# A change to a kernel

A Trainium2 kernel in raw Bass. Each change is traced through the code before it is run; then its result is given, and at the end why.

## The inputs

From the reference program:

~~~python
D_MODEL = 1024
BATCH = 1
SEQ = 1024
DEPTH = 2
N_HEADS = 16
HEAD_DIM = 64
ROPE_THETA = 10000.0
RMS_EPS = 1e-6
NEG_INF = -1e30
BIG = 1e30
NSA_KV_GROUPS = 2
CMP_BLOCK = 32
CMP_STRIDE = 16
CMP_HIDDEN = 256
SEL_BLOCK = 64
SEL_TOP_N = 16
WINDOW = 512
NSA_Q_BLOCK = 32
DSA_KV_RANK = 256
IDX_HEADS = 8
IDX_DIM = 64
DSA_TOP_K_MAX = 256
DSA_Q_BLOCK = 128
D_FF = 2816
CONV_WIDTH = 3
NSA_Q_W = N_HEADS * HEAD_DIM
NSA_KV_W = NSA_KV_GROUPS * HEAD_DIM
NSA_IN_W = NSA_Q_W + 6 * NSA_KV_W + 3 * N_HEADS
DSA_IN_W = N_HEADS * HEAD_DIM + DSA_KV_RANK + IDX_HEADS * IDX_DIM + IDX_DIM + IDX_HEADS
N_NSA = (DEPTH + 1) // 2
N_DSA = DEPTH // 2
kernel_name = "hybrid_nsa_dsa_convffn_trunk"
_drawn_inputs = setup_inputs
def setup_inputs(seed: int = 0) -> dict:
    key = jax.random.key(seed)
    ks = jax.random.split(key, 20)
    dh = HEAD_DIM
    def nrm(k, shape, scale):
        return jax.random.normal(k, shape, dtype=jnp.float32) * scale
    return {
        "x": nrm(ks[0], (BATCH, SEQ, D_MODEL), 1.0),
        "norm_g": 1.0 + nrm(ks[1], (DEPTH, 4, D_MODEL), 0.02),
        "nsa_w_in": nrm(ks[2], (N_NSA, D_MODEL, NSA_IN_W), D_MODEL ** -0.5),
        "nsa_cmp_pe_k": nrm(ks[3], (N_NSA, CMP_BLOCK, dh), 0.1),
        "nsa_cmp_w1_k": nrm(ks[4], (N_NSA, CMP_BLOCK * dh, CMP_HIDDEN), (CMP_BLOCK * dh) ** -0.5),
        "nsa_cmp_w2_k": nrm(ks[5], (N_NSA, CMP_HIDDEN, dh), CMP_HIDDEN ** -0.5),
        "nsa_cmp_pe_v": nrm(ks[6], (N_NSA, CMP_BLOCK, dh), 0.1),
        "nsa_cmp_w1_v": nrm(ks[7], (N_NSA, CMP_BLOCK * dh, CMP_HIDDEN), (CMP_BLOCK * dh) ** -0.5),
        "nsa_cmp_w2_v": nrm(ks[8], (N_NSA, CMP_HIDDEN, dh), CMP_HIDDEN ** -0.5),
        "nsa_w_out": nrm(ks[9], (N_NSA, N_HEADS * dh, D_MODEL), (N_HEADS * dh) ** -0.5),
        "dsa_w_in": nrm(ks[10], (N_DSA, D_MODEL, DSA_IN_W), D_MODEL ** -0.5),
        "dsa_kv_norm": 1.0 + nrm(ks[11], (N_DSA, DSA_KV_RANK), 0.02),
        "dsa_w_uk": nrm(ks[12], (N_DSA, DSA_KV_RANK, dh), DSA_KV_RANK ** -0.5),
        "dsa_w_uv": nrm(ks[13], (N_DSA, DSA_KV_RANK, dh), DSA_KV_RANK ** -0.5),
        "dsa_w_out": nrm(ks[14], (N_DSA, N_HEADS * dh, D_MODEL), (N_HEADS * dh) ** -0.5),
        "ffn_w_up": nrm(ks[15], (DEPTH, D_MODEL, 2 * D_FF), D_MODEL ** -0.5),
        "ffn_conv_w": nrm(ks[16], (DEPTH, CONV_WIDTH, 2 * D_FF), CONV_WIDTH ** -0.5),
        "ffn_conv_b": nrm(ks[17], (DEPTH, 2 * D_FF), 0.02),
        "ffn_w_down": nrm(ks[18], (DEPTH, D_FF, D_MODEL), D_FF ** -0.5),
    }
def setup_inputs(seed=0):
    import zlib
    import numpy as np
    out = dict(_drawn_inputs(seed))
    spreads = {}
    factors = {'nsa_cmp_pe_k': 2.682, 'dsa_kv_norm': 4.97}
    for name, (base, spread) in spreads.items():
        noise = np.random.default_rng([zlib.crc32(name.encode()), seed]).standard_normal(out[name].shape)
        drawn = base * np.exp(spread * noise) if base else spread * noise
        out[name] = __import__('jax').numpy.asarray(drawn.astype(out[name].dtype))
    for name, factor in factors.items():
        out[name] = (out[name] * factor).astype(out[name].dtype)
    return out
~~~

## The kernel

This version passes the check below. Parts that the changes do not touch are left out, as marked.

~~~python
import concourse.bass as bass
from concourse import mybir
from collections import namedtuple
from contextlib import ExitStack
F32 = mybir.dt.float32
F32R = mybir.dt.float32r
BF16 = mybir.dt.bfloat16
I32 = mybir.dt.int32
I16 = mybir.dt.int16
U16 = mybir.dt.uint16
ALU = mybir.AluOpType
ACT = mybir.ActivationFunctionType
AX = mybir.AxisListType
P = 128
T = 1024
D = 1024
DT = D // P
HALF = 512
QT = T // P
# ... lines 20 to 24 left out
HALF_GROUPS = CT_FF // 2
GROUPS = 2 * HALF_GROUPS
# ... lines 27 to 30 left out
MASKED = -1e30
# ... lines 32 to 182 left out
def trunk(nc, A, out):
    ctx = ExitStack()
    with ctx:
        def semaphore(name):
            return ctx.enter_context(nc.semaphore(name))
# ... lines 188 to 195 left out
        IDENT = sb("IDENT", [P, P], F32)
        ONES = sb("ONES", [P, P], F32)
        EPSC = sb("EPSC", [P, 1], F32)
# ... lines 199 to 201 left out
        XT = [sb("XT_a", [P, DT, T], F32, scope)]
        XN = sb("XN", [P, QT, D], F32, scope)
        SQ = [sb("SQ_a", [P, 2, DT, HALF], F32, scope)]
        RT = [sb("RT_a", [P, 2, HALF], F32, scope)]
# ... lines 206 to 247 left out
        Y = []
        FF = []
        for tag in ("b", "c"):
# ... lines 251 to 265 left out
            XO = sb("XO_" + tag, [P, 8, HALF], F32, inner)
# ... lines 267 to 314 left out
        PS = ctx.enter_context(nc.psum_tensor("PS", [P, 8, HALF], F32))
        def bank(b):
            return PS[:, b, :]
# ... lines 318 to 364 left out
        def load(sp, info, src, shape=None, it=0):
# ... lines 366 to 371 left out
        def split(pool, info, it=0, after=False):
# ... lines 373 to 380 left out
            nc.gpsimd.tensor_scalar(WH[:, s, :], WR[:, r, :], 1.0, 0.0, ALU.mult,
                                    ALU.add).then_inc(w_hi, 1)
# ... lines 383 to 412 left out
        def g_col(layer, which, dt):
            n = (layer * 4 + which) * DT + dt
            return COLS[:, n:n + 1]
# ... lines 416 to 425 left out
        n_sq, n_acc, n_sum, n_root, n_rec, n_y, n_x, n_h, n_hh, n_hl = (
            [semaphore(f"n_{what}{hf}") for hf in range(2)]
# ... lines 428 to 430 left out
        gains = {(0, "pre"): (0, 0)}
# ... lines 432 to 437 left out
        def pass_no(site, kind):
            return 0 if site == 0 else 2 * site - (1 if kind == "post" else 0)
        def tokens(hf):
            return slice(hf * HALF, (hf + 1) * HALF)
        def normalized(engine, hf, site):
            engine.wait_ge(n_hl[hf], 8 * (site + 1))
        def residual(engine, hf, site):
            engine.wait_ge(n_x[hf], 8 * site)
        def summed(site, kind, dt):
            return 7 * (pass_no(site, kind) - 1) + max(dt, 1)
        def post_square_act(act, site, hf, dt, src):
            b = site_buf[site]
            if dt >= 2:
                act.wait_ge(n_acc[hf], summed(site, "post", dt - 2))
            elif hf == 1:
                act.wait_ge(n_acc[0], summed(site, "post", dt + 6))
            nc.scalar.activation(SQ[b][:, dt % 2, :], src, ACT.Square).then_inc(n_sq[hf], 1)
        def pre_square_act(act, site, hf, dt):
            b = site_buf[site]
            act.wait_ge(n_x[hf], 8 * (site - 1) + dt + 1)
            if dt >= 3:
                act.wait_ge(n_acc[hf], summed(site, "pre", dt - 3))
# ... lines 460 to 463 left out
            nc.scalar.activation(SQ[b][:, 2 + dt % 3, :], XT[b][:, dt, tokens(hf)],
                                 ACT.Square).then_inc(n_sq[hf], 1)
        def root_act(act, site, kind, hf):
            act.wait_ge(n_sum[hf], pass_no(site, kind) + 1)
            nc.scalar.activation(RT[site_buf[site]][:, hf, :], bank(7), ACT.Sqrt, bias=EPSC[:, 0:1],
                                 scale=1.0 / D).then_inc(n_root[hf], 1)
# ... lines 470 to 473 left out
        def sum_dve(dve, site, kind, hf, dt):
            b, k = site_buf[site], pass_no(site, kind)
            slot = (lambda x: x % 2) if kind == "post" else (lambda x: 2 + x % 3)
            dve.wait_ge(n_sq[hf], 8 * k + dt + 1)
            first = SQ[b][:, slot(0), :] if dt == 1 else RT[b][:, hf, :]
            if dt >= 2:
                dve.wait_ge(n_acc[hf], summed(site, kind, dt - 1))
            nc.vector.tensor_tensor(RT[b][:, hf, :], first, SQ[b][:, slot(dt), :],
                                    ALU.add).then_inc(n_acc[hf], 1)
        def reciprocal_dve(dve, site, kind, hf):
            k, r = pass_no(site, kind), RT[site_buf[site]][:, hf, :]
            dve.wait_ge(n_root[hf], k + 1)
            nc.vector.reciprocal(r, r).then_inc(n_rec[hf], 1)
            dve.wait_ge(n_rec[hf], k + 1)
        def post_apply_dve(dve, site, hf, d0, d1):
            b = site_buf[site]
            if d0 == 0 and site in (1, 3):
                dve.wait_ge(restored, 16 * (1 if site == 1 else 2))
            for x in range(d0, d1 + 1):
                if x < d1:
                    y = Y[b - 1][:, x, tokens(hf)]
                    nc.vector.scalar_tensor_tensor(
                        out=y, in0=y, scalar=g_col(*gains[site, "post"], x), in1=RT[b][:, hf, :],
                        op0=ALU.mult, op1=ALU.mult).then_inc(n_y[hf], 1)
                if x > d0:
                    x_old = XT[b][:, x - 1, tokens(hf)]
                    dve.wait_ge(n_y[hf], 8 * (site - 1) + x)
                    nc.vector.tensor_tensor(x_old, x_old, Y[b - 1][:, x - 1, tokens(hf)],
                                            ALU.add).then_inc(n_x[hf], 1)
        def pre_apply_dve(dve, site, hf, dt):
# ... lines 504 to 506 left out
            nc.vector.scalar_tensor_tensor(
                out=SQ[b][:, 2 + dt % 3, :], in0=XT[b][:, dt, tokens(hf)],
                scalar=g_col(*gains[site, "pre"], dt), in1=RT[b][:, hf, :], op0=ALU.mult,
                op1=ALU.mult).then_inc(n_h[hf], 1)
# ... lines 511 to 515 left out
        def stat_pe(pe, site, kind, hf):
            b, k = site_buf[site], pass_no(site, kind)
            if (site, kind, hf) != (1, "post", 0):
                before = {("post", 0): (1, k - 1), ("pre", 0): (0, k - 1),
                          ("post", 1): (0, k + 1), ("pre", 1): (1, k - 1)}[kind, hf]
                if site == 4 and hf == 1:
                    before = (0, k)
                pe.wait_ge(n_root[before[0]], before[1] + 1)
            pe.wait_ge(n_acc[hf], summed(site, kind, 7))
            nc.tensor.matmul(bank(7), ONES[:, :], RT[b][:, hf, :], start=True,
                             stop=True).then_inc(n_sum[hf], 1)
        def first_norm_act(act):
            for hf in range(2):
                for dt in range(DT):
                    nc.scalar.activation(SQ[0][:, hf, dt, :], XT[0][:, dt, tokens(hf)],
                                         ACT.Square).then_inc(n_sq[hf], 1)
            for hf in range(2):
                act.wait_ge(n_sum[hf], 1)
                nc.scalar.activation(RT[0][:, hf, :], bank(6 + hf), ACT.Sqrt, bias=EPSC[:, 0:1],
                                     scale=1.0 / D).then_inc(n_root[hf], 1)
# ... lines 536 to 539 left out
        def first_norm_dve(dve):
            for hf in range(2):
                reciprocal_dve(dve, 0, "pre", hf)
                for dt in range(DT):
                    nc.vector.scalar_tensor_tensor(
                        out=SQ[0][:, hf, dt, :], in0=XT[0][:, dt, tokens(hf)],
                        scalar=g_col(0, 0, dt), in1=RT[0][:, hf, :], op0=ALU.mult,
                        op1=ALU.mult).then_inc(n_h[hf], 1)
# ... lines 548 to 553 left out
        def first_norm_pe(pe):
            for hf in range(2):
                for dt in range(DT):
                    pe.wait_ge(n_sq[hf], dt + 1)
                    last = nc.tensor.matmul(bank(6 + hf), ONES[:, :], SQ[0][:, hf, dt, :],
                                            start=dt == 0, stop=dt == DT - 1)
                last.then_inc(n_sum[hf], 1)
        a_rot, a_t1, a_t2, a_qf, a_qhi, a_qlo, a_ready, a_pk, a_md, a_mc, a_me, a_ex, a_pv, a_ov = (
            semaphore("a_" + x) for x in ("rot", "t1", "t2", "qf", "qhi", "qlo", "ready", "pk", "md",
                                          "mc", "me", "ex", "pv", "ov"))
        a_rc, a_rr, a_tm, a_tt, a_hh, a_hl, a_zero = (
            semaphore("a_" + x) for x in ("rc", "rr", "tm", "tt", "hh", "hl", "zero"))
# ... lines 566 to 604 left out
        def rotate_act(dst, src, scale=1.0):
            for q in range(4):
                o = 32 * (q ^ 1)
                last = nc.scalar.activation(dst[32 * q:32 * q + 32, :], src[o:o + 32, :], ACT.Copy,
                                            scale=scale)
# ... lines 610 to 692 left out
        def ring_pe(pe, a, step):
            for y in a.plan.ring_at.get(step, ()):
# ... lines 695 to 705 left out
                else:
                    pe.wait_ge(a_md, a.md0 + a.plan.total[x])
                    pe.wait_ge(a_mc, a.mc0 + a.plan.extra[x])
                    nc.tensor.transpose(PS[:, ring_bank(a, y), 0:P], a.B["NM"][:, x % 2, :],
                                        IDENT[:, :]).then_inc(a_pk, 1)
# ... lines 711 to 849 left out
        def peak_dve(dve, a, y, x):
# ... lines 851 to 856 left out
            if p.kind == "cmp":
# ... lines 858 to 862 left out
                nc.vector.tensor_tensor(dst, src, mask, ALU.add).then_inc(a_md, 1)
# ... lines 864 to 893 left out
        def sums_dve(dve, a, rb):
# ... lines 895 to 897 left out
            if a.nb == 1:
                nc.vector.reciprocal(R5, R4).then_inc(a_rr, 1)
                return
            nc.vector.reciprocal(R4, R4).then_inc(a_rc, 1)
# ... lines 902 to 904 left out
            nc.vector.tensor_tensor(R5, R4, a.B["G4"][:, hf, gate:gate + 4:3, :],
                                    ALU.mult).then_inc(a_rr, 1)
        def apply_dve(dve, a, rb):
            slot, r, b = rb % a.ns, rb // a.nb, rb % a.nb
            T, TMP = a.B["T"][:, r % 2, :], a.B["TMP"][:, :]
# ... lines 910 to 914 left out
            nc.vector.tensor_tensor(T if b == 0 else TMP, a.B["OP"][:, slot, :], a.B["RB"][:, slot, :],
                                    ALU.mult).then_inc(a_tm, 1)
            if b:
                dve.wait_ge(a_tm, a.rb0 + rb + 1)
                nc.vector.tensor_tensor(T, T, TMP, ALU.add).then_inc(a_tt, 1)
# ... lines 920 to 959 left out
        def attention_sp(sp, a, wout, layer_no):
# ... lines 961 to 1005 left out
            sp.dma_start(XT[layer_no + 1][:, :, :], x_save).then_inc(restored, 16)
# ... lines 1007 to 1027 left out
        def outproj_act(act, a, n):
            site = 2 * n + 1
            squares, highs = {1: (0, 3), 2: (3, 6), 3: (6, 8)}, {6: (0, 3), 7: (3, 8)}
            for k in range(2 * DT):
# ... lines 1032 to 1036 left out
                nc.scalar.activation(Y[n][:, m, tokens(hf)], bank(k % 4), ACT.Copy).then_inc(out_ev, 1)
# ... lines 1038 to 1088 left out
        class Ffn:
            def __init__(self, tag):
                self.up, self.dn = up_mm, down_mm
                self.zero = semaphore(tag + "_zero")
                self.ue = semaphore(tag + "_ue")
# ... lines 1094 to 1099 left out
                self.da = semaphore(tag + "_da")
# ... lines 1101 to 1131 left out
        def down_pe(pe, n, g):
# ... lines 1133 to 1136 left out
            for m in range(DT):
                x = DT * gg + m
                if x >= 3:
                    pe.wait_ge(f.da, x - 2)
# ... lines 1141 to 1145 left out
        def ffn_pe(pe, n):
            up_pe(pe, n, 0)
            for g in range(GROUPS):
                if g + 1 < GROUPS:
                    up_pe(pe, n, g + 1)
                if g in STAT_POST:
                    stat_pe(pe, step_site(n, g), "post", STAT_POST[g])
                if g in STAT_PRE and (step_site(n, g), "pre") in gains:
                    stat_pe(pe, step_site(n, g), "pre", STAT_PRE[g])
# ... lines 1155 to 1160 left out
        def up_act(act, n, g):
            gg, B = GROUPS * n + g, FF[n]
            hf = g // HALF_GROUPS
            for c in range(2):
                ch = 2 * (g % HALF_GROUPS) + c
                for vg in range(2):
# ... lines 1167 to 1175 left out
                    if hf == 0:
                        nc.scalar.activation(halo, PS[:, t, HALF - 2:HALF], ACT.Copy)
# ... lines 1178 to 1180 left out
                    nc.scalar.activation(C[:, c, :], bank(t), ACT.Identity, bias=tap(n, 3, ch, vg),
                                         scale=tap(n, 2, ch, vg)).then_inc(f.ue, 1)
# ... lines 1183 to 1190 left out
        def convolve_dve(dve, n, g, t):
            gg, B = GROUPS * n + g, FF[n]
# ... lines 1193 to 1197 left out
            nc.vector.scalar_tensor_tensor(
                out=C, in0=B["U"][:, vg, 1:1 + HALF], scalar=tap(n, 1, ch, vg), in1=C,
                op0=ALU.mult, op1=ALU.add).then_inc(f.ce, 1)
            dve.wait_ge(f.ce, q + 1)
            nc.vector.scalar_tensor_tensor(
                out=C, in0=B["U"][:, vg, 0:HALF], scalar=tap(n, 0, ch, vg), in1=C,
                op0=ALU.mult, op1=ALU.add).then_inc(f.cv, 1)
            if ffn_place(g) + t + 3 < TILES:
                low_split_dve(dve, ffn_tile(n, ffn_place(g) + t + 3))
        def hidden_dve(dve, n, g, c):
            gg, B = GROUPS * n + g, FF[n]
            dve.wait_ge(f.gl, 2 * gg + c + 1)
            nc.vector.tensor_tensor(B["CV"][:, c, :], B["CV"][:, c, :], B["CG"][:, c, :],
                                    ALU.mult).then_inc(f.mu, 1)
        def hidden_low_dve(dve, n, g, c):
            gg, B = GROUPS * n + g, FF[n]
# ... lines 1214 to 1219 left out
        def down_dve(dve, n, g, m0, m1):
            gg, hf = GROUPS * n + g, g // HALF_GROUPS
            for m in range(m0, m1):
                x = DT * gg + m
                y = Y[n][:, m, tokens(hf)]
                dve.wait_ge(f.dn, x + 1)
                if g % HALF_GROUPS == 0:
                    nc.vector.tensor_copy(y, bank(4 + x % 3)).then_inc(f.da, 1)
                else:
                    nc.vector.tensor_tensor(y, bank(4 + x % 3), y, ALU.add).then_inc(f.da, 1)
        def ffn_act(act, n):
            base = GROUPS * n
            act.wait_ge(f.zero, n + 1)
            up_act(act, n, 0)
            for g in range(GROUPS):
                if g + 1 < GROUPS:
# ... lines 1236 to 1241 left out
                if g == 11:
                    for dt in range(DT):
                        act.wait_ge(f.da, DT * (base + 10) + dt + 1)
                        post_square_act(act, site, 0, dt, Y[n][:, dt, tokens(0)])
                if g in STAT_POST:
                    root_act(act, site, "post", STAT_POST[g])
                if n == 1 and 14 <= g < 22:
                    first_outputs_act(act, g - 14)
                if (site, "pre") not in gains:
# ... lines 1251 to 1254 left out
                if g in STAT_PRE:
                    root_act(act, site, "pre", STAT_PRE[g])
                if g in HIGHS:
                    hf, d0, d1 = HIGHS[g]
                    for dt in range(d0, d1):
                        high_act(act, site, hf, dt)
# ... lines 1261 to 1268 stand in the diff
                for dt in range(DT):
                    high_act(act, 2, 1, dt)
        def ffn_dve(dve, n):
            B = FF[n]
            nc.vector.memset(B["U"][:, :, 0:2], 0.0).then_inc(f.zero, 1)
# ... lines 1274 to 1283 left out
            for g in range(GROUPS):
                if g + 1 < GROUPS:
# ... lines 1286 to 1294 left out
                else:
                    for m in range(DT + 2):
                        if m < DT:
                            down_dve(dve, n, g, m, m + 1)
                        if m >= 3:
                            sum_dve(dve, 2 * n + 2, "post", 1, m - 2)
                    break
                site = step_site(n, g)
                if g == 11:
                    for dt in range(1, DT):
                        sum_dve(dve, site, "post", 0, dt)
                if g in (0, 12):
                    reciprocal_dve(dve, site, "post", STAT_POST[g])
                    post_apply_dve(dve, site, STAT_POST[g], 0, 4)
                if g in (1, 13):
                    post_apply_dve(dve, site, STAT_POST[g - 1], 4, DT)
                if (site, "pre") not in gains:
                    continue
                if g in (2, 14):
                    for dt in range(1, DT):
                        sum_dve(dve, site, "pre", 1 if g == 2 else 0, dt)
                if g in STAT_PRE:
                    reciprocal_dve(dve, site, "pre", STAT_PRE[g])
                if g in HIGHS:
                    hf, d0, d1 = HIGHS[g]
                    for dt in range(d0, d1):
                        low_dve(dve, site, hf, dt)
                if g in APPLIES:
# ... lines 1323 to 1331 stand in the diff
                for dt in range(DT + 1):
                    if dt < DT:
# ... lines 1334 to 1346 stand in the diff
            wd = A["ffn_w_down"][n].rearrange("(c p) n -> c p n", p=P)
            for kind, g, c in ffn_order():
                tile = 2 * (g % HALF_GROUPS)
                if kind == "up":
                    col = (tile + c // 2) * P + (c % 2) * DFF
                    load(sp, p["up"][g][c], wu[:, :, col:col + P], DT)
# ... lines 1353 to 1374 left out
        def prep0_sp(sp):
# ... lines 1376 to 1389 left out
            for kv, name in enumerate(("nsa_cmp_w2_k", "nsa_cmp_w2_v")):
                sp.dma_start(N["W2F"][:, kv, :, :],
                             A[name][0].rearrange("(a p) d -> p a d", p=P)).then_inc(S["w2"], 16)
            for kv, name in enumerate(("nsa_cmp_w1_k", "nsa_cmp_w1_v")):
# ... lines 1394 to 1405 left out
            for hf in range(2):
                sp.dma_start(N["G4"][:, hf, :, :],
                             gate_save[:, tokens(hf)].rearrange("g (p j) -> p g j", j=4)
# ... lines 1409 to 1420 left out
        def prep0_pool(pool):
# ... lines 1422 to 1424 left out
            for k in range(ROUNDS):
                pool.wait_ge(a_rot, a.q0 + k + 1)
                rot = N["ROTQ"][:, k % 2, :]
                nc.gpsimd.tensor_tensor(rot, rot, N["SIN"][:, tokens(k % 2)],
                                        ALU.mult).then_inc(a_t2, 1)
# ... lines 1430 to 1433 left out
        def prep0_pe(pe):
            S, a = sem0, A0
            def value_transposes(v):
# ... lines 1437 to 1440 left out
                for blk in range(4):
                    last = nc.tensor.transpose(PS[:, 4 + v % 2, blk * P:(blk + 1) * P],
                                               N["VT"][:, v % 2, blk * P:(blk + 1) * P], IDENT[:, :])
# ... lines 1444 to 1455 left out
            for q in range(8):
# ... lines 1457 to 1462 left out
                for st in range(4):
                    for ht in range(2):
                        c = st * 256 + ht * P
                        last = product(PS[:, 2 * kv + ht, 0:P], WH[:, info["split"], c:c + P],
# ... lines 1467 to 1499 left out
        def prep0_act(act):
# ... lines 1501 to 1506 left out
            for u in range(15):
                if u < 14:
# ... lines 1509 to 1541 left out
                    else:
                        act.wait_ge(S["vtr"], 3 + hf)
                        nc.scalar.activation(N["VT"][64:128, hf, :], src[64:128, :], ACT.Exp,
                                             scale=-1.0).then_inc(S["ev"], 1)
# ... lines 1546 to 1580 left out
            rotate_act(N["ROT"][:, 0:P], PS[:, 4, 0:P]).then_inc(S["c2ev"], 1)
# ... lines 1582 to 1609 left out
        def prep0_dve(dve):
# ... lines 1611 to 1640 left out
            for u in range(15):
                if u < 14 and u // 2 in KEY_TILES:
# ... lines 1643 to 1649 left out
                    nc.vector.tensor_tensor(QF[:, :], QF[:, :], ROT[:, :], ALU.add).then_inc(S["rope"], 1)
# ... lines 1651 to 1660 left out
            for q in range(8):
# ... lines 1662 to 1668 left out
                if q in (2, 3):
# ... lines 1670 to 1673 left out
                    nc.vector.reciprocal(gate, gate).then_inc(S["vdone"], 1)
# ... lines 1675 to 1698 left out
            nc.vector.tensor_tensor(QF, QF, ROT, ALU.add).then_inc(S["rope"], 1)
# ... lines 1700 to 1704 left out
            for k in range(ROUNDS + 1):
# ... lines 1706 to 1711 left out
                if k < ROUNDS:
# ... lines 1713 to 1715 left out
                    nc.vector.scalar_tensor_tensor(out=N["QFQ"][:, k % 2, :], in0=bank(6 + k % 2),
                                                   scalar=0.125, in1=N["COS"][:, tokens(k % 2)],
                                                   op0=ALU.mult, op1=ALU.mult).then_inc(a_t1, 1)
# ... lines 1719 to 1726 left out
                if k < ROUNDS:
                    dve.wait_ge(a_t1, a.q0 + k + 1)
                    dve.wait_ge(a_t2, a.q0 + k + 1)
                    nc.vector.tensor_tensor(N["QFQ"][:, k % 2, :], N["QFQ"][:, k % 2, :],
                                            N["ROTQ"][:, k % 2, :], ALU.add).then_inc(a_qf, 1)
        prep0 = dict(sp_loads=prep0_loads, sp=prep0_sp, pool=prep0_pool, pe=prep0_pe, act=prep0_act,
                     dve=prep0_dve)
        sem1 = {name: semaphore("k1_" + name) for name in (
# ... lines 1735 to 1759 left out
        def late_queries_pool(pool, m):
# ... lines 1761 to 1765 left out
            nc.gpsimd.tensor_tensor(value, value, M["LC"][:, :], ALU.mult).then_inc(a_t1, 1)
            nc.gpsimd.tensor_tensor(turned, turned, M["LS"][:, :], ALU.mult).then_inc(a_t2, 1)
            pool.wait_ge(a_t1, a.q0 + e + 1)
            pool.wait_ge(a_t2, a.q0 + e + 1)
            nc.gpsimd.tensor_tensor(value, value, turned, ALU.add).then_inc(a_qf, 1)
# ... lines 1771 to 1835 left out
        def prep1_pool(pool):
# ... lines 1837 to 1840 left out
            for m in range(PAIRS):
                pool.wait_ge(S["turn0"], 64 * (m + 1))
                nc.gpsimd.tensor_tensor(QUERY, QUERY, M["COS"][:, 0:HALF], ALU.mult).then_inc(a_t1, 1)
                nc.gpsimd.tensor_tensor(TURNED, TURNED, M["SIN"][:, 0:HALF], ALU.mult).then_inc(a_t2, 1)
                pool.wait_ge(a_t1, a.q0 + m + 1)
                pool.wait_ge(a_t2, a.q0 + m + 1)
                nc.gpsimd.tensor_tensor(QUERY, QUERY, TURNED, ALU.add).then_inc(a_qf, 1)
# ... lines 1848 to 1857 left out
        def latent_units_pe(pe, x0, x1):
            S = sem1
            for x in range(x0, x1):
                j, hf = LATENT_UNITS[x]
                pe.wait_ge(w_split, L1["c"][j]["n"] + 1)
                if x == 6:
                    pe.wait_ge(S["rot"], 1)
                    pe.wait_ge(S["t1"], 1)
                elif x >= 4:
                    pe.wait_ge(S["ev"], (1, 2, 0, 3)[x - 4])
                for k in range(DT):
                    pe.wait_ge(n_hl[hf], 8 * 2 + k + 1)
                    last = project(bank(x % 4), L1["c"][j], hf, k, k + 1)
                last.then_inc(k1_mm, 1)
# ... lines 1872 to 1961 left out
        def prep1_act(act):
            S, a = sem1, A1
            QF, ROT = M["QF"], M["ROT"]
            def turn(c, src, w, scale=1.0):
                if c:
                    act.wait_ge(S["rope"], c)
                rotate_act(ROT[:, 0:w], src, scale).then_inc(S["rot"], 1)
# ... lines 1969 to 2007 left out
            for x, (j, hf) in enumerate(LATENT_UNITS):
# ... lines 2009 to 2025 left out
                if x == 6:
                    for hf in range(2):
                        act.wait_ge(S["sum"], hf + 1)
                        nc.scalar.activation(M["E1"][:, tokens(hf)], bank(6 + hf), ACT.Sqrt,
                                             bias=EPSC[:, 0:1], scale=1.0 / 256).then_inc(S["root"], 1)
# ... lines 2031 to 2069 left out
            def query_step(m, step):
                if step < 2:
# ... lines 2072 to 2078 left out
                    nc.scalar.activation(dst, bank(4 + k % 4), ACT.Copy, scale=0.125).then_inc(a_rot, 1)
# ... lines 2080 to 2084 left out
            for bit in range(31):
                act.wait_ge(S["cand"], bit + 1)
                x = 14 - bit if bit < 15 else 30 - bit
                nc.scalar.activation(PS[:, 1, 0:6], M["CAND"][:, :], ACT.Identity,
                                     bias=M["LESS"][:, x:x + 1])
# ... lines 2090 to 2096 left out
                for i in {18: (2, 3), 22: (4, 5), 26: (6,), 30: (7,)}.get(bit, ()):
                    act.wait_ge(S["signed"], 1)
                    nc.scalar.activation(tile_of("Z", i), tile_of("Z", i), ACT.Copy,
                                         scale=M["SG"][:, i - 2:i - 1]).then_inc(S["signed"], 1)
# ... lines 2101 to 2103 left out
        def mask_act(act, i):
            act.wait_ge(sem1["nonsel"], i - 1)
            nc.scalar.activation(tile_of("MASK", i), tile_of("MASK", i), ACT.Copy,
                                 scale=MASKED).then_inc(sem1["mask"], 1)
# ... lines 2108 to 2112 left out
        def threshold_bits(dve, source, bits, before):
            S, CNT, CAND, KT = sem1, M["CNT"], M["CAND"], PS[:, 0, 0:6]
# ... lines 2115 to 2137 left out
        def mask_dve(dve, i, piece):
# ... lines 2139 to 2150 left out
            if piece == 2:
# ... lines 2152 to 2154 left out
                nc.vector.scalar_tensor_tensor(out=tile_of("MASK", i), in0=Z, scalar=thr, in1=equal,
                                               op0=ALU.is_lt, op1=ALU.add).then_inc(sem1["nonsel"], 1)
                dve.wait_ge(sem1["nonsel"], i - 1)
        def prep1_dve(dve):
            S = sem1
            QF, ROT = M["QF"], M["ROT"]
            def rope(c, src, w, tok, scale=1.0):
# ... lines 2162 to 2165 left out
                nc.vector.scalar_tensor_tensor(out=QF[:, 0:w], in0=src, scalar=scale, in1=M["COS"][:, tok],
                                               op0=ALU.mult, op1=ALU.mult).then_inc(S["t1"], 1)
                link1(dve, nc.vector.tensor_tensor(ROT[:, 0:w], ROT[:, 0:w], M["SIN"][:, tok], ALU.mult))
                nc.vector.tensor_tensor(QF[:, 0:w], QF[:, 0:w], ROT[:, 0:w], ALU.add).then_inc(S["rope"], 1)
# ... lines 2170 to 2185 left out
            def accumulate(j, n):
# ... lines 2187 to 2191 left out
                nc.vector.scalar_tensor_tensor(
                    out=tile_of("Z", i), in0=M["R"][:, n % 2, 0:(i + 1) * P],
                    scalar=M["WI"][:, i, 2 * j + h:2 * j + h + 1], in1=tile_of("Z", i), op0=ALU.mult,
                    op1=ALU.add).then_inc(S["acc"], 1)
# ... lines 2196 to 2215 left out
            for hf in range(2):
                tok = tokens(hf)
# ... lines 2218 to 2224 left out
            for hf in range(2):
                dve.wait_ge(S["vtr"], hf + 1)
                nc.vector.tensor_scalar(M["WI"][:, 4 * hf:4 * hf + 4, :],
                                        bank(4 + hf).rearrange("p (b n) -> p b n", b=4)[:, :, 120:128],
                                        8.0 ** -0.5, None, ALU.mult).then_inc(S["vdone"], 1)
            index_rope(0, 2)
            dve.wait_ge(S["root"], 2)
            link1(dve, nc.vector.reciprocal(M["E1"][:, 0:HALF], M["E1"][:, 0:HALF]))
            index_low(0, 2)
            link1(dve, nc.vector.reciprocal(M["E1"][:, HALF:T], M["E1"][:, HALF:T]))
            for c in range(2):
                last = nc.vector.scalar_tensor_tensor(
                    out=M["C"][:, c, :], in0=M["C"][:, c, :], scalar=COLS[:, KVN + c:KVN + c + 1],
                    in1=M["E1"][:, :], op0=ALU.mult, op1=ALU.mult)
# ... lines 2239 to 2253 left out
            for n in range(12):
                accumulate(1, n)
                if n == 0:
                    rope(4, bank(4), HALF, tokens(0))
                if n == 2:
                    latent_low(0)
                if n == 3:
                    rope(5, bank(5), HALF, tokens(1))
# ... lines 2262 to 2276 left out
            CNT, POS, SG, KK = M["CNT"], M["POS"], M["SG"], M["KK"]
            for i in range(2, QT):
                last = nc.vector.tensor_scalar(tile_of("MASK", i), tile_of("Z", i), 0.0, None, ALU.is_ge,
                                               ALU.add, accum_out=CNT[:, i - 2:i - 1])
            link1(dve, last)
            link1(dve, nc.vector.tensor_scalar(POS[:, :], CNT[:, :], float(TOPK), None, ALU.is_ge))
            nc.vector.tensor_scalar(SG[:, :], POS[:, :], 2.0, -1.0, ALU.mult, ALU.add)
            link1(dve, nc.vector.tensor_tensor(KK[:, :], POS[:, :], M["KMUL"][:, :], ALU.mult))
            nc.vector.tensor_tensor(KK[:, :], KK[:, :], M["KCON"][:, :], ALU.add)
            for i in range(2, QT):
                last = nc.vector.tensor_scalar(tile_of("Z", i), tile_of("Z", i), SG[:, i - 2:i - 1], None,
                                               ALU.mult)
# ... lines 2289 to 2292 left out
            for i in range(2, QT):
                last = nc.vector.tensor_scalar(tile_of("MASK", i), tile_of("HI", i), M["TA"][:, i - 2:i - 1],
                                               None, ALU.is_gt, ALU.add, accum_out=CNT[:, i - 2:i - 1])
# ... lines 2296 to 2298 left out
            for i in range(2, QT):
                a, b = i * (i + 1) // 2 - 3, (i + 1) * (i + 2) // 2 - 3
                last = nc.vector.scalar_tensor_tensor(
                    out=M["LO"][:, a:b, :], in0=M["HI"][:, a:b, :], scalar=M["TA"][:, i - 2:i - 1],
                    in1=halves[:, a:b, :, 0], op0=ALU.is_equal, op1=ALU.mult)
# ... lines 2304 to 2310 left out
            link1(dve, nc.vector.tensor_tensor(THR[:, 0, :], THR[:, 0, :], THR[:, 1, :], ALU.bitwise_or))
            link1(dve, nc.vector.tensor_tensor(M["THV"][:, :], THR[:, 0, :].bitcast(F32), SG[:, :], ALU.mult))
            for i in (2, 3):
                for piece in range(3):
                    mask_dve(dve, i, piece)
            dve.sem_inc(a_ready, 2)
# ... lines 2317 to 2322 stand in the diff
        stored = semaphore("stored")
        stored_first = [semaphore(f"stored_first{x}") for x in range(3)]
        def output(n):
            t, hd = n // 2, n % 2
            return out[0, t * P:(t + 1) * P, hd * HALF:(hd + 1) * HALF]
        def first_outputs_pe(pe, n):
            residual(pe, 0, 4)
            if n:
                pe.wait_ge(xo_first_ev, n)
            for d in range(4):
                last = nc.tensor.transpose(PS[:, 7, d * P:(d + 1) * P],
                                           XT[2][:, 4 * (n % 2) + d, (n // 2) * P:(n // 2 + 1) * P],
                                           IDENT[:, :])
            last.then_inc(xo_first_tr, 1)
        def first_outputs_act(act, n):
# ... lines 2338 to 2340 left out
            nc.scalar.activation(SQ[2][:, 2 + n % 3, :], bank(7), ACT.Copy).then_inc(xo_first_ev, 1)
            act.wait_ge(xo_first_ev, n + 1)
            act.dma_start(output(n), SQ[2][:, 2 + n % 3, :]).then_inc(stored_first[n % 3], 16)
        ORDER = [(t, hd) for hd in range(2) for t in range(4, QT)]
        block = ctx.enter_context(nc.Block())
        @block.sync
        def _(sp):
            sp.dma_start(IDENT[:, :], A["c_ident"]).then_inc(consts, 16)
# ... lines 2349 to 2354 left out
            for n, name in enumerate(("nsa_cmp_pe_k", "nsa_cmp_pe_v")):
# ... lines 2356 to 2366 left out
            sp.dma_start(x_save, XT[0][:, :, :]).then_inc(saved, 16)
            prep0["sp"](sp)
            attention_sp(sp, A0, lambda m: w_out("nsa_w_out", m), 0)
            ffn_sp(sp, 0)
            prep1["sp_loads"](sp)
            for hf in range(2):
                residual(sp, hf, 2)
            sp.dma_start(x_save, XT[1][:, :, :]).then_inc(saved, 16)
            prep1["sp"](sp)
# ... lines 2376 to 2382 stand in the diff
                sp.wait_ge(stored_first[x], 16 * (3 if x < 2 else 2))
        @block.gpsimd
        def _(pool):
            prep0["pool"](pool)
            attention_pool(pool, A0)
            outproj_pool(pool, A0, 0)
# ... lines 2389 to 2392 left out
        def _(act):
            for n in range(1, 16, 2):
                act.wait_ge(x_tr, n + 1)
                nc.scalar.activation(XT[0][:, 4:8, (n // 2) * P:(n // 2 + 1) * P],
# ... lines 2397 to 2401 left out
            first_norm_act(act)
            prep0["act"](act)
            attention_act(act, A0)
            outproj_act(act, A0, 0)
            ffn_act(act, 0)
            prep1["act"](act)
# ... lines 2408 to 2416 stand in the diff
            nc.vector.memset(ONES[:, :], 1.0).then_inc(ready, 1)
            dve.sem_inc(out_ev, 4)
            for n in range(0, 16, 2):
                dve.wait_ge(x_tr, n + 1)
                nc.vector.tensor_copy(XT[0][:, 0:4, (n // 2) * P:(n // 2 + 1) * P],
                                      bank(n % 4).rearrange("p (d t) -> p d t", d=4)).then_inc(x_ev[0], 1)
            for n in range(4):
# ... lines 2424 to 2426 left out
                nc.vector.tensor_copy(dst, PS[:, 4 + n % 2, 0:w]).then_inc(cols_ev, 1)
# ... lines 2428 to 2434 left out
            first_norm_dve(dve)
            prep0["dve"](dve)
            attention_dve(dve, A0)
            outproj_dve(dve, A0, 0)
            ffn_dve(dve, 0)
            prep1["dve"](dve)
# ... lines 2441 to 2449 stand in the diff
            for t in range(QT):
                pe.wait_ge(x_in[t], 16)
                for hd in range(2):
                    n = 2 * t + hd
                    if n >= 4:
                        pe.wait_ge(x_ev[n % 2], n // 2 - 1)
                    for d in range(4):
                        last = nc.tensor.transpose(PS[:, n % 4, d * P:(d + 1) * P],
                                                   XN[:, t, (4 * hd + d) * P:(4 * hd + d + 1) * P],
                                                   IDENT[:, :])
                    last.then_inc(x_tr, 1)
            pe.wait_ge(rows, 16 * 8)
            for n in range(4):
                w = (98, P, P, 96)[n]
                if n >= 2:
                    pe.wait_ge(cols_ev, n - 1)
                nc.tensor.transpose(PS[:, 4 + n % 2, 0:w], ROWS[0:w, n, :],
                                    IDENT[0:w, 0:w]).then_inc(cols_tr, 1)
            pe.wait_ge(ready, 1)
            first_norm_pe(pe)
            prep0["pe"](pe)
# ... lines 2471 to 2490 stand in the diff
def tables():
    import numpy as np
    def bf16(a):
        return (np.ascontiguousarray(a, np.float32).view(np.uint32) >> 16).astype(np.uint16)
    p = np.arange(P)
    inv = np.float32(10000.0) ** (-np.arange(32, dtype=np.float32) / np.float32(32))
# ... lines 2497 to 2513 left out
def kernel(**inputs):
# ... lines 2515 to 2524 left out
    out = nc.dram_tensor("out_0", (1, T, D), F32, kind="ExternalOutput").ap()
    trunk(nc, A, out)
    return run_bass_kernel_spmd(nc, [arrays], core_ids=[0]).results[0]["out_0"]
~~~

## The check

Each version is built for the chip and then run in the instruction-level simulator with its race detector on. The run must end, and the outputs must be finite and agree with the reference within bounds. A version can fail by a data race, a semaphore race, a deadlock, NaN or inf, wrong values, a read of memory that it has not written, or a refusal by the build. The simulator fills memory that was never written with NaN and refuses most reads of bytes that still belong to an earlier tile.

## Change 1, to the kernel above

~~~diff
--- before.py
+++ after.py
@@ -1261,8 +1261,10 @@
             for dt in range(DT):
                 act.wait_ge(f.da, DT * (base + 21) + dt + 1)
                 post_square_act(act, 2 * n + 2, 1, dt, Y[n][:, dt, tokens(1)])
-            root_act(act, 2 * n + 2, "post", 1)
+                if n == 1:
+                    gained_act(act, dt)
             if n == 0:
+                root_act(act, 2, "post", 1)
                 for dt in range(DT):
                     pre_square_act(act, 2, 1, dt)
                 root_act(act, 2, "pre", 1)
@@ -1323,9 +1325,9 @@
                     hf, d0, d1 = APPLIES[g]
                     for dt in range(d0, d1):
                         pre_apply_dve(dve, site, hf, dt)
-            reciprocal_dve(dve, 2 * n + 2, "post", 1)
-            post_apply_dve(dve, 2 * n + 2, 1, 0, DT)
             if n == 0:
+                reciprocal_dve(dve, 2, "post", 1)
+                post_apply_dve(dve, 2, 1, 0, DT)
                 for dt in range(1, DT):
                     sum_dve(dve, 2, "pre", 1, dt)
                 reciprocal_dve(dve, 2, "pre", 1)
@@ -1334,13 +1336,70 @@
                         pre_apply_dve(dve, 2, 1, dt)
                     if dt > 0:
                         low_dve(dve, 2, 1, dt - 1)
-        def last_norm_pe(pe, n):
-            if n == 0:
-                latent_units_pe(pe, 0, 1)
-            stat_pe(pe, 2 * n + 2, "post", 1)
-            if n == 0:
-                latent_units_pe(pe, 1, 3)
-                stat_pe(pe, 2, "pre", 1)
+        def last_norm_pe(pe):
+            stat_pe(pe, 2, "post", 1)
+            stat_pe(pe, 2, "pre", 1)
+        def gained_act(act, dt):
+            y = Y[1][:, dt, tokens(1)]
+            act.wait_ge(n_sq[1], 8 * pass_no(4, "post") + dt + 1)
+            nc.scalar.activation(y, y, ACT.Copy, scale=g_col(*gains[4, "post"], dt)).then_inc(n_y[1], 1)
+        def residual_part_pe(pe, x):
+            t, hd = ORDER[x]
+            if x >= 4:
+                pe.wait_ge(xo_ev[1], x - 3)
+            for d in range(4):
+                last = nc.tensor.transpose(PS[:, x % 4, d * P:(d + 1) * P],
+                                           XT[2][:, 4 * hd + d, t * P:(t + 1) * P], IDENT[:, :])
+            last.then_inc(xo_tr, 1)
+        def branch_part_pe(pe, x):
+            t, hd = ORDER[x]
+            pe.wait_ge(n_y[1], 8 * 3 + 4 * (hd + 1))
+            if x < 3:
+                pe.wait_ge(f.da, 2 * DT * GROUPS)
+            else:
+                pe.wait_ge(xo_ev[0], x - 2)
+            for d in range(4):
+                last = nc.tensor.transpose(PS[:, 4 + x % 3, d * P:(d + 1) * P],
+                                           Y[1][:, 4 * hd + d, t * P:(t + 1) * P], IDENT[:, :])
+            last.then_inc(yo_tr, 1)
+        def token_sums_pe(pe):
+            pe.wait_ge(n_acc[1], summed(4, "post", 7))
+            pe.wait_ge(xo_first_ev, 8)
+            for c in range(4):
+                last = nc.tensor.matmul(PS[:, 7, c:c + 1], RT[2][:, 1, c * P:(c + 1) * P], ONES[:, 0:1],
+                                        start=True, stop=True)
+            last.then_inc(n_sum[1], 1)
+        def outputs_pe(pe):
+            for x in range(4):
+                residual_part_pe(pe, x)
+            branch_part_pe(pe, 0)
+            token_sums_pe(pe)
+            for x in range(1, 8):
+                branch_part_pe(pe, x)
+                if x + 3 < 8:
+                    residual_part_pe(pe, x + 3)
+        def residual_part_act(act, x):
+            act.wait_ge(xo_tr, x + 1)
+            nc.scalar.activation(XO[:, x, :], bank(x % 4), ACT.Copy).then_inc(xo_ev[1], 1)
+        def outputs_act(act):
+            for x in range(2):
+                residual_part_act(act, x)
+            act.wait_ge(n_sum[1], pass_no(4, "post") + 1)
+            nc.scalar.activation(RT[2][:, 0, 0:4], PS[:, 7, 0:4], ACT.Sqrt, bias=EPSC[:, 0:1],
+                                 scale=1.0 / D).then_inc(n_root[1], 1)
+            for x in range(2, 8):
+                residual_part_act(act, x)
+        def outputs_dve(dve):
+            dve.wait_ge(n_root[1], pass_no(4, "post") + 1)
+            nc.vector.reciprocal(RT[2][:, 0, 4:8], RT[2][:, 0, 0:4]).then_inc(n_rec[1], 1)
+            dve.wait_ge(n_rec[1], pass_no(4, "post") + 1)
+            for x in range(8):
+                t = ORDER[x][0]
+                dve.wait_ge(yo_tr, x + 1)
+                dve.wait_ge(xo_ev[1], x + 1)
+                nc.vector.scalar_tensor_tensor(out=XO[:, x, :], in0=bank(4 + x % 3),
+                                               scalar=RT[2][:, 0, t:t + 1], in1=XO[:, x, :],
+                                               op0=ALU.mult, op1=ALU.add).then_inc(xo_ev[0], 1)
         def ffn_sp(sp, n):
             p = F[n]
             wu = A["ffn_w_up"][n].rearrange("(k p) n -> p k n", p=P)
@@ -2317,6 +2376,7 @@
         prep1 = dict(sp_loads=prep1_loads, sp=prep1_sp, pool=prep1_pool, pe=prep1_pe, act=prep1_act,
                      dve=prep1_dve)
         xo_tr = semaphore("xo_tr")
+        yo_tr = semaphore("yo_tr")
         xo_ev = [semaphore("xo_ev_d"), semaphore("xo_ev_a")]
         xo_first_tr = semaphore("xo_first_tr")
         xo_first_ev = semaphore("xo_first_ev")
@@ -2376,7 +2436,7 @@
             attention_sp(sp, A1, lambda m: w_out("dsa_w_out", m), 1)
             ffn_sp(sp, 1)
             for x, (t, hd) in enumerate(ORDER):
-                sp.wait_ge(xo_ev[x % 2], x // 2 + 1)
+                sp.wait_ge(xo_ev[0], x + 1)
                 sp.dma_start(output(2 * t + hd), XO[:, x, :]).then_inc(stored, 16)
             sp.wait_ge(stored, 16 * 8)
             for x in range(3):
@@ -2408,9 +2468,7 @@
             attention_act(act, A1)
             outproj_act(act, A1, 1)
             ffn_act(act, 1)
-            for x in range(1, 8, 2):
-                act.wait_ge(xo_tr, x + 1)
-                nc.scalar.activation(XO[:, x, :], bank(x % 4), ACT.Copy).then_inc(xo_ev[1], 1)
+            outputs_act(act)
         @block.vector
         def _(dve):
             nc.vector.memset(EPSC[:, :], EPS)
@@ -2441,9 +2499,7 @@
             attention_dve(dve, A1)
             outproj_dve(dve, A1, 1)
             ffn_dve(dve, 1)
-            for x in range(0, 8, 2):
-                dve.wait_ge(xo_tr, x + 1)
-                nc.vector.tensor_copy(XO[:, x, :], bank(x % 4)).then_inc(xo_ev[0], 1)
+            outputs_dve(dve)
         @block.tensor
         def _(pe):
             pe.wait_ge(consts, 16)
@@ -2471,20 +2527,12 @@
             attention_pe(pe, A0)
             outproj_pe(pe, A0, 0)
             ffn_pe(pe, 0)
-            last_norm_pe(pe, 0)
+            last_norm_pe(pe)
             prep1["pe"](pe)
             attention_pe(pe, A1)
             outproj_pe(pe, A1, 1)
             ffn_pe(pe, 1)
-            last_norm_pe(pe, 1)
-            for x, (t, hd) in enumerate(ORDER):
-                pe.wait_ge(n_x[1], 8 * 3 + 4 * (hd + 1))
-                if x >= 4:
-                    pe.wait_ge(xo_ev[x % 2], x // 2 - 1)
-                for d in range(4):
-                    last = nc.tensor.transpose(PS[:, x % 4, d * P:(d + 1) * P],
-                                               XT[2][:, 4 * hd + d, t * P:(t + 1) * P], IDENT[:, :])
-                last.then_inc(xo_tr, 1)
+            outputs_pe(pe)
 _INS = ["x", "norm_g", "nsa_w_in", "nsa_cmp_pe_k", "nsa_cmp_w1_k", "nsa_cmp_w2_k", "nsa_cmp_pe_v",
         "nsa_cmp_w1_v", "nsa_cmp_w2_v", "nsa_w_out", "dsa_w_in", "dsa_kv_norm", "dsa_w_uk", "dsa_w_uv",
         "dsa_w_out", "ffn_w_up", "ffn_conv_w", "ffn_conv_b", "ffn_w_down"]
~~~

### Trace

1. Hunks, in order.
- ffn_act tail: for n==1, `gained_act` follows each post square. `root_act` for site 4 half 1 goes.
- ffn_dve tail: reciprocal and post apply stay only for n==0.
- `last_norm_pe` loses its `n` argument and both `latent_units_pe` calls. New functions follow: gained_act, residual_part_pe/act, branch_part_pe, token_sums_pe, outputs_pe/act/dve. They touch Y[1], XT[2], RT[2], XO, banks 0-3, 4-6 and 7, and n_y, n_sum, n_root, n_rec, xo_tr, yo_tr, xo_ev.
- New semaphore `yo_tr`.
- SP output loop: waits `xo_ev[0]` only.
- ACT, DVE and PE tails: old XO copies and transposes go, and the new functions are called.

2. gained_act on Y[1]. `act.wait_ge(n_sq[1], 8 * pass_no(4, "post") + dt + 1)`: pass_no(4,"post") = 7, so dt=0 waits for 57 and dt=7 for 64. Half 1 has had seven passes of 8 squares, 56, and the square of dt raises it to 57+dt. The in-place scale therefore follows the completed read of raw Y. The last write of y is `down_dve`, whose f.da was awaited just before (8*(22+21)+dt+1, at most 352). The square stays ungained, as the norm needs.

3. n_y[1]. post_apply_dve at sites 1, 2 and 3 gives 24, and its site 4 call for half 1 is removed. ACT adds 8. `pe.wait_ge(n_y[1], 8 * 3 + 4 * (hd + 1))` is 28 for hd 0 and 32 for hd 1: d-tiles 0-3, then 4-7. The earlier DVE increments are ordered before ACT's through the FFN's data path, so the two writers do not blur the count.

4. Token sums. `PS[:, 7, c:c + 1]` gets RT[2][:,1, c block].T @ ONES[:,0:1], with K=128 feature lanes, M=128 tokens, N=1. All four matmuls use start=True in one bank. Does the last one destroy earlier columns? The Trainium skill's PSUM page says first_mm clears bits, not data, and nothing accumulates here, so the columns stay. Bank 7 was last read by first_outputs_act, and `pe.wait_ge(xo_first_ev, 8)` covers all eight reads. RT is complete at `summed(4, "post", 7)` = 7*6+7 = 49.

5. Root and reciprocal. n_sum[1] goes from 7 to 8, and ACT waits for 8. ACT writes RT[2][:,0,0:4]. That row was read by DVE's half-0 post apply. Those reads precede n_x[0] = 32, which `residual(pe, 0, 4)` waits for before the first outputs, and ACT had to receive those. DVE writes columns 4:8 and waits on n_rec[1] ≥ 8 before using them. `scalar=RT[2][:, 0, t:t + 1]` with t=4..7 picks column 4+c for block c = t-4: correct.

6. Residual banks 0-3 for x<4 carry no wait. Can the last up tiles still be read there? PE has already issued down_pe for group 21, whose operands are the hidden tiles made from every up tile, so ACT's bank reads precede by data. The down_pe wait lines themselves are left out, but the passing kernel needs that dependency. At x=4 the wait is xo_ev[1] ≥ 1, and at x=7 it is ≥ 4: each is the previous user of that bank.

7. Branch banks 4+x%3. For x<3, f.da ≥ 2*8*22 = 352, all down results evacuated. For x=3, xo_ev[0] ≥ 1; for x=7, ≥ 5, the count after DVE's x=4, which used the same bank 5. DVE's scalar_tensor_tensor has one PSUM input and one SBUF input, which is legal.

8. Is there a cycle at the end? PE runs residuals 0-3, branch 0, sums. ACT copies 0 and 1, then takes the root. PE's residual 4 and 5 need xo_ev[1] of 1 and 2, available before the root. Branch 3 needs DVE x=0, which needs the root, yo_tr 1 and xo_ev[1] 1: all earlier. Residual 6 needs ACT's copy 2, after the root. There is no cycle. SP waits for xo_ev[0] x+1 from DVE, eight increments for eight stores.

9. The removed calls. Before, for n=0: `latent_units_pe(pe, 0, 1)`, then the post statistic, then `latent_units_pe(pe, 1, 3)`, then the pre statistic. These issue units 0, 1 and 2, each ending `last.then_inc(k1_mm, 1)` and filling banks 0, 1 and 2. The new `last_norm_pe` holds only the two stat_pe calls. Who issues units 0-2 now? The call after it is `prep1["pe"](pe)`, and the diff has no hunk between the FFN section and `prep1 = dict(...)`, so prep1's PE body is unchanged. Its lines are left out. In the passing kernel each unit must run once: a second run of 0-2 would push k1_mm three too high and overwrite banks 0-2 with no wait for x<4. So the unchanged body starts at unit 3. Nothing printed replaces the lost units.

10. Following it. prep1_act runs `for x, (j, hf) in enumerate(LATENT_UNITS)` over all units. Its wait line is left out, but k1_mm is the units' completion count. PE's first unit is now x=3, raising k1_mm to 1, which ACT would take for unit 0 while bank 0 still holds FFN data. Units 4, 5 and 7 wait for `S["ev"]` of 1, 2 and 3, so the shifted signals may let the pipeline run on for a while with wrong contents. The total is then three short. A wait for the last units' count can never be met, so ACT stops, DVE stops behind it, and PE, SP and the pool stop after them.

11. Could something fail earlier? With shifted signals ACT might read bank 3 on unit 6's signal while unit 7 writes it. That depends on the ev order in unseen lines, so a race is possible but not certain. Wrong values would need the run to end. Step 9's reading rests on the old kernel having passed.

12. Weighing. The new output tail (steps 2-8) holds together; its riskiest access, the token sums in bank 7, is closed by `pe.wait_ge(xo_first_ev, 8)`. The lost latent units are decisive: three k1_mm increments are missing for the second layer's preparation, which is met long before the new tail. The forecast is a hang, with a PSUM race on the shifted banks as the lesser possibility.

Verdict before the run: it deadlocks (chance of passing: 6 in 100).

### Result

The version deadlocked.

~~~text
DeadlockException: Deadlock detected!
simulate(): machine quiescent with 32 timeline(s) still parked — deadlock:
  core 0 I-1021: parked on SemWait { wait: SyncWait { sync_type: semaphore, id: 113, ant_name: Some("w_split"), wait_mode: sem_ge_imm, wait_value: Some(175), wait_reg: None }, receive_overhead_ns: 0 }
  core 0 I-12207: parked on SemWait { wait: SyncWait { sync_type: semaphore, id: 217, ant_name: Some("k1_rh"), wait_mode: sem_ge_imm, wait_value: Some(1), wait_reg: None }, receive_overhead_ns: 7 }
  core 0 I-2028: parked on SemWait { wait: SyncWait { sync_type: semaphore, id: 104, ant_name: Some("k1_mm"), wait_mode: sem_ge_imm, wait_value: Some(4), wait_reg: None }, receive_overhead_ns: 35 }
  core 0 I-23626: parked on SemWait { wait: SyncWait { sync_type: semaphore, id: 221, ant_name: Some("k1_sq"), wait_mode: sem_ge_imm, wait_value: Some(4), wait_reg: None }, receive_overhead_ns: 29 }
[cut]
~~~

## Trying a fix

Steps 9 and 10 of the trace found this fault. The message, printed only in part, shows a wait for `k1_mm` at 4 never met, and `k1_sq` at 4 behind it. A repair must issue latent units 0 to 2 again at their old places.

~~~diff
--- before.py
+++ after.py
@@ -1338,5 +1338,7 @@
                         low_dve(dve, 2, 1, dt - 1)
         def last_norm_pe(pe):
+            latent_units_pe(pe, 0, 1)
             stat_pe(pe, 2, "post", 1)
+            latent_units_pe(pe, 1, 3)
             stat_pe(pe, 2, "pre", 1)
         def gained_act(act, dt):
~~~

The three calls restore the first layer's order on the tensor engine, so units 0 to 2 fill their banks and `k1_mm` counts as before. The function now runs only for that layer, so no test of `n` is needed. The remaining risk is the new output tail, which the hang hid: early writes to `XO`, whose placement is left out, and the reuse of `RT[2][:, 0, 0:4]`. The printed waits cover the other accesses. Chance of passing: 87 in 100.

The patched version passed the check.

The run confirms that the three units cure the hang; it was not run on a chip. Nothing the change set out to do is given up. Four statements need correction. "The three calls" are two calls, which issue three units. "`k1_sq` at 4 behind it" guesses an order that the message does not give. "The printed waits cover the other accesses" is too wide: `residual_part_pe` has no wait for x < 4 and rests partly on left-out lines. "must" names one place: just before `prep1["pe"](pe)` is likely another.

## Why change 1 failed

The rule comes from the code: a count wait is met only if enough of its increments are issued. In the passing kernel, the calls under `if n == 0` in `last_norm_pe` supplied the first three of `k1_mm`: one before the post statistic, and two between it and the pre statistic.

A chip would be harmed too: the Trainium skill's page on debugging hangs lists unsatisfiable semaphore waits as a cause of kernel hangs.

The trace in hindsight. The trace's forecast was right, by the right cause. Step 9 decided it: the two removed calls and the unchanged preparation body.

Its claim that the body "starts at unit 3" rests on left-out lines; the patched version's pass, with exactly units 0 to 2 restored, supports it. Step 10 also leaned on unseen waits. Its shifted-signal picture fits the message, but "A wait for the last units' count" is not where the run stopped: the parked wait is for 4, while units up to 7 exist.

The recounts in steps 2 to 7 hold: 57 to 64, 28 and 32, 49, 8 and 352. The pass of the patched version supports the output tail in the simulator. Step 11's possible race did not come about in this run: if the body starts at unit 3, the signal of unit 6 is the fourth of `k1_mm`, and the message shows a wait for 4 never met, so unit 7 was not reached.

To carry over. When a helper is rewritten, list every call in its removed body, including those for another phase interleaved there, and find who now issues each one's semaphore increments and results.
